# A change to a kernel

A Trainium2 kernel in Tile. Each change is traced through the code before it is run; then its result is given, and at the end why.

## The inputs

From the reference program:

~~~python
D_MODEL = 1024
BATCH = 1
SEQ = 2048
DEPTH = 1
GRID_W = 64
HEAD_DIM = 64
NA_HEADS = D_MODEL // 256
NA_WIDTH = NA_HEADS * HEAD_DIM
NA_KR_MAX = 8
NA_KC = 16
MLA_HEADS = D_MODEL // 128
MLA_NOPE = 64
MLA_ROPE = 32
MLA_V = 64
MLA_Q_RANK = 384
MLA_KV_RANK = 256
MLA_WIDTH = MLA_HEADS * MLA_V
ROPE_THETA = 10000.0
Q_BLOCK = 128
CONV_WIDTH = D_MODEL // 4
CONV_K = 3
D_MIX = NA_WIDTH + MLA_WIDTH + CONV_WIDTH
D_IN = 3 * NA_WIDTH + MLA_Q_RANK + MLA_KV_RANK + MLA_ROPE + 3 * CONV_WIDTH
OUT_GROUPS = D_MIX // HEAD_DIM
D_FF = -(-8 * D_MODEL // (3 * 256)) * 256
EPS = 1e-6
kernel_name = 'hybrid_na_mla_shortconv_encoder'
_drawn_inputs = setup_inputs
def setup_inputs(seed: int = 0) -> dict:
    key = jax.random.key(seed)
    ks = jax.random.split(key, 24)
    f32 = jnp.float32
    def dense(k, shape, fan_in, mult=1.0):
        return jax.random.normal(k, shape, f32) * (mult * fan_in ** -0.5)
    def gain(k, shape):
        return 1.0 + 0.05 * jax.random.normal(k, shape, f32)
    def small(k, shape, s):
        return s * jax.random.normal(k, shape, f32)
    L = DEPTH
    return {
        'x': jax.random.normal(ks[0], (BATCH, SEQ, D_MODEL), f32),
        'c': jax.random.normal(ks[1], (BATCH, D_MODEL), f32),
        'positions': jnp.broadcast_to(jnp.arange(SEQ, dtype=jnp.int32), (BATCH, SEQ)),
        'norm1_g': gain(ks[2], (L, D_MODEL)),
        'norm2_g': gain(ks[3], (L, D_MODEL)),
        'w_ada': dense(ks[4], (L, D_MODEL, 6 * D_MODEL), D_MODEL, 0.5),
        'b_ada': small(ks[5], (L, 6 * D_MODEL), 0.02),
        'w_in': dense(ks[6], (L, D_MODEL, D_IN), D_MODEL),
        'na_q_g': gain(ks[7], (L, HEAD_DIM)),
        'na_k_g': gain(ks[8], (L, HEAD_DIM)),
        'na_rpb': small(ks[9], (L, NA_HEADS, 2 * NA_KR_MAX - 1, 2 * NA_KC - 1), 0.05),
        'mla_q_a_g': gain(ks[10], (L, MLA_Q_RANK)),
        'mla_kv_a_g': gain(ks[11], (L, MLA_KV_RANK)),
        'mla_w_uq': dense(ks[12], (L, MLA_Q_RANK, MLA_HEADS * (MLA_NOPE + MLA_ROPE)), MLA_Q_RANK),
        'mla_w_ukv': dense(ks[13], (L, MLA_KV_RANK, MLA_HEADS * (MLA_NOPE + MLA_V)), MLA_KV_RANK),
        'mla_qn_g': gain(ks[14], (L, MLA_NOPE)),
        'mla_kn_g': gain(ks[15], (L, MLA_NOPE)),
        'mla_qr_g': gain(ks[16], (L, MLA_ROPE)),
        'mla_kr_g': gain(ks[17], (L, MLA_ROPE)),
        'conv_w': dense(ks[18], (L, CONV_K, CONV_WIDTH), CONV_K),
        'conv_b': small(ks[19], (L, CONV_WIDTH), 0.02),
        'out_norm_g': gain(ks[20], (L, D_MIX)),
        'w_out': dense(ks[21], (L, D_MIX, D_MODEL), D_MIX),
        'w_gu': dense(ks[22], (L, D_MODEL, 2 * D_FF), D_MODEL),
        'w_down': dense(ks[23], (L, D_FF, D_MODEL), D_FF),
    }
def setup_inputs(seed=0):
    import zlib
    import numpy as np
    out = dict(_drawn_inputs(seed))
    spreads = {}
    factors = {'norm1_g': 3.715,
     'norm2_g': 4.034,
     'na_q_g': 8.0,
     'na_k_g': 8.0,
     'na_rpb': 8.0,
     'mla_q_a_g': 8.0,
     'mla_kv_a_g': 5.076,
     'mla_qn_g': 8.0,
     'mla_kn_g': 8.0,
     'mla_qr_g': 8.0,
     'mla_kr_g': 8.0,
     'conv_b': 64.0,
     'out_norm_g': 4.079}
    for name, (base, spread) in spreads.items():
        noise = np.random.default_rng([zlib.crc32(name.encode()), seed]).standard_normal(out[name].shape)
        drawn = base * np.exp(spread * noise) if base else spread * noise
        out[name] = __import__('jax').numpy.asarray(drawn.astype(out[name].dtype))
    for name, factor in factors.items():
        out[name] = (out[name] * factor).astype(out[name].dtype)
    return out
~~~

## The kernel

This version passes the check below. Parts that the changes do not touch are left out, as marked.

~~~python
import math
from collections import deque
from contextlib import ExitStack
from functools import partial
import numpy as np
import concourse.bass as bass
import concourse.tile as tile
from concourse import mybir
from concourse.masks import make_identity
from concourse._compat import with_exitstack
F32 = mybir.dt.float32
F32R = mybir.dt.float32r
# ... lines 13 to 17 left out
ET = mybir.EngineType
PSUM = bass.MemoryType.PSUM
DRAM = bass.MemoryType.DRAM
P = 128
T = 2048
D = 1024
KD = D // P
CH = 512
NCH = T // CH
# ... lines 27 to 35 left out
FF = 2816
NFF = FF // P
# ... lines 38 to 55 left out
RWIN = [(0, 11), (4, 15), (12, 15), (20, 12)]
# ... lines 57 to 68 left out
def encoder_trunk(ctx: ExitStack, tc: tile.TileContext, x, cols, pos, inv, rg, ind, sel, b_ada, w_ada, w_adat, crow, w_in, w_conv3,
# ... lines 70 to 72 left out
    dma = nc.sync.dma_start
# ... lines 74 to 78 left out
    wdt = scratch([2 * FF, CH], "wdt")
# ... lines 80 to 111 left out
    with ExitStack() as c1:
# ... lines 113 to 142 left out
        def ada_load(i, f, e):
            wt = ada.tile([P, D], F32, name="wt")
            r0 = (2 * i + e) * D + f * P
            dma(wt, w_adat[r0:r0 + P])
# ... lines 147 to 156 left out
        def ada_rows(dst, c0, j):
            js = slice(j * CH, (j + 1) * CH)
            st = {}
            def load(k0):
                if k0 == 0:
                    dma(dst[:, js], b_ada[:, c0 + j * CH:c0 + (j + 1) * CH].broadcast_to([P, CH]))
                    st["acc"] = adacc.tile([P, CH], F32, name="acc")
                acc = st["acc"]
                wt = ada.tile([P, 2, CH], F32, name="wt")
                dma(wt, w_ada[k0 * P:(k0 + 2) * P, c0 + j * CH:c0 + (j + 1) * CH].rearrange("(k p) n -> p k n", p=P))
                for k in range(2):
                    ck = cact[:, k0 + k:k0 + k + 1]
                    if k0 + k == 0:
                        v.tensor_scalar(acc, wt[:, k], ck, None, ALU.mult)
                    else:
                        v.scalar_tensor_tensor(acc, wt[:, k], ck, acc, ALU.mult, ALU.add)
            def put():
                ps = bank_tp()
                pe.matmul(ps, ones_f, st["acc"], start=True, stop=True)
                v.tensor_tensor(out=dst[:, js], in0=dst[:, js], in1=ps, op=ALU.add)
            return [partial(load, k0) for k0 in range(0, KD, 2)] + [lambda: None, lambda: None, put]
# ... lines 178 to 182 left out
        def rope_tables():
# ... lines 184 to 199 left out
            v.tensor_scalar(rn, rn, MAGIC, None, ALU.subtract)
# ... lines 201 to 220 left out
        def split_w(raw, kk, n, eng=v):
# ... lines 222 to 224 left out
            eng.tensor_tensor(out=lo[:, :kk, :n], in0=raw[:, :kk, :n], in1=hi[:, :kk, :n].bitcast(F32),
                              op=ALU.subtract)
# ... lines 227 to 234 left out
        stream, loaded, split, taken = [], [], [], [0]
        def load_upto(n):
            while len(loaded) < min(n, len(stream)):
                loaded.append(load_raw(stream[len(loaded)][0]))
        def split_upto(n, eng=v):
            while len(split) < min(n, len(stream)):
                _, kk, w = stream[len(split)]
                e = g if len(split) > KD + 1 and len(split) % 2 == 0 else eng
# ... lines 243 to 249 left out
        side, slow, rare, ticks = deque(), deque(), deque(), [0]
# ... lines 251 to 261 left out
        def tok_major(ps, hT, nk, n, k, hi, lo):
            first, last = k == 0, k == nk - 1
# ... lines 264 to 266 left out
            for t in range(NTT):
                sl = slice(t * P, (t + 1) * P)
                pe.matmul(ps[t][:, :n], th[:, sl], hi, start=first, stop=False)
# ... lines 270 to 278 left out
        def proj(hT, nk, n, before=None):
# ... lines 280 to 288 left out
        def transposes(src, w):
            tp = bank_tp()
            for t in range(NTT):
                pe.transpose(out=tp[:w, t * P:(t + 1) * P], in_=src(t), identity=ident)
            return tp
        def split_scaled(tp, hi, lo, gcol, w=P):
            s.activation(hi, tp, AF.Copy, scale=gcol)
            v.scalar_tensor_tensor(lo, tp, gcol, hi.bitcast(F32), ALU.mult, ALU.subtract)
# ... lines 297 to 315 left out
        def modulate(tp, hT, f, eng, scalar=False):
# ... lines 317 to 324 left out
            eng.tensor_tensor(out=tl, in0=hf, in1=th.bitcast(F32), op=ALU.subtract)
# ... lines 326 to 374 left out
        def t_ckv(c, a, ckvT):
# ... lines 376 to 383 left out
            def flip_r():
# ... lines 385 to 388 left out
                v.tensor_tensor(out=el[:ROPE], in0=tp[:ROPE], in1=eh[:ROPE].bitcast(F32), op=ALU.subtract)
# ... lines 390 to 409 left out
        def t_nqk(c, qk):
            csl = slice(c * CH, (c + 1) * CH)
            def flip(j):
# ... lines 413 to 415 left out
                if j < 2:
# ... lines 417 to 421 left out
                    g.tensor_tensor(out=el, in0=tg, in1=eh.bitcast(F32), op=ALU.subtract)
# ... lines 423 to 438 left out
        def feat_major(ps, hT, k, hi, lo):
            first, last = k == 0, k == KD - 1
            th, tl = hT[k]
            for i in range(3):
                sl = slice(i * P, (i + 1) * P)
                pe.matmul(ps[i], hi[:, sl], th, start=first, stop=False)
# ... lines 445 to 458 left out
        def conv(c, j, ps, gc=None):
# ... lines 460 to 473 left out
            if c == NCH - 1:
# ... lines 475 to 521 left out
        def t_uq(c, a, grp):
# ... lines 523 to 532 left out
            def flip_r():
# ... lines 534 to 537 left out
                v.tensor_tensor(out=el, in0=tp, in1=eh.bitcast(F32), op=ALU.subtract)
# ... lines 539 to 562 left out
        def queue_w(parts, nk, n):
            for k0, kk in steps(nk):
                stream.append((parts(k0, kk), kk, n))
        w_cq = cols_of(w_in, 768, QR)
        for k0 in range(0, KD, 2):
            stream += [(w_cq(k0, 2), 2, QR), (w_conv(0, k0), 2, 3 * P)]
        for c in range(NCH):
# ... lines 570 to 579 left out
            if c == NCH - 1:
                queue_w(cols_of(w_ukv, CH, CH), 2, CH)
            queue_w(lambda k0, kk: w_conv(1, k0), KD, 3 * P)
            if c < NCH - 1:
# ... lines 584 to 586 left out
        with ExitStack() as c0:
            for name, n in (("tp", 1), ("mm", 7)):
                banks[name] = c0.enter_context(tc.tile_pool(name=name + "0", bufs=n, reuse_waits="tile", space=PSUM))
            with tc.manual_schedule(engines={ET.PE, ET.Activation, ET.DVE, ET.Pool, ET.SP}):
# ... lines 591 to 642 left out
        def drain():
            while side:
                tick()
        with tc.manual_schedule(engines={ET.PE, ET.SP}):
            for c in range(NCH):
                lastc = c == NCH - 1
# ... lines 649 to 654 left out
                drain()
# ... lines 656 to 664 left out
                drain()
# ... lines 666 to 669 left out
                drain()
# ... lines 671 to 673 left out
                drain()
# ... lines 675 to 694 left out
    with ExitStack() as c3:
# ... lines 696 to 716 left out
        def load_rest(h, q3):
# ... lines 718 to 721 left out
            heads[h][5] = lambda r, qc: q3[qc * len(q3) // NCH][r, qc * CH % (T // len(q3)):][:, :CH]
# ... lines 723 to 734 left out
        mla = [(h, qc) for h in range(MH) for qc in range(NCH)]
        mxs = {}
        with ExitStack() as c2:
# ... lines 738 to 756 left out
            def load_unit(r, cg):
                r0, nr = RWIN[r]
# ... lines 759 to 765 left out
                for e in range(4):
                    n = len(range(e, nr, 4))
                    dma(vt[e * wc:(e + 1) * wc, :n], rows[:, r0 + e:r0 + nr:4])
# ... lines 769 to 776 left out
            def scores(r, cg, h):
                r0, nr = RWIN[r]
# ... lines 779 to 782 left out
                for i in range(2):
                    kw = nks[i][:, h].rearrange("p (r q) -> p r q", q=GW)[:, r0:r0 + nr, c0:c0 + wc]
# ... lines 785 to 827 left out
            S1, S2 = 3, 5
            M0 = len(units) - 22
            NKA = (len(raws) - 18, len(raws) - 4)
            with tc.manual_schedule(engines={ET.SP}):
                with tc.high_priority():
                    for c in range(NCH):
# ... lines 834 to 843 left out
                for i in range(len(units) + S2):
# ... lines 845 to 859 left out
                    if 0 <= i - S1 < len(units):
                        pts[i - S1] = flip(*units[i - S1], prs.pop(i - S1))
                    w = i - S2
                    if 0 <= w < len(units) and w % 2:
                        r, cg, h = units[w]
                        values(r, cg, h // 2, (pts.pop(w - 1), pts.pop(w)))
                hds.append(mk3("hdb", 1, side="right"))
                load_head(1)
        mk = mk3
        tTa = mk4("tTa", 1)
        small = mk4("small3", 4)
        t2 = mk4("t2", 6)
        dwr = mk4("dwr", 4)
        c5 = ctx.enter_context(ExitStack())
        sqp = c5.enter_context(tc.tile_pool(name="sqp", bufs=1, reuse_waits="tile"))
        k3p = c5.enter_context(tc.tile_pool(name="k3p", bufs=1, reuse_waits="tile"))
        k3 = k3p.tile([P, T // 2], F32R, name="k3")
        for e in range(2):
            dma(k3[e * HD:e * HD + ROPE].bitcast(F32).rearrange("p (t n) -> p t n", n=P),
                krl.rearrange("p (t e n) -> p t e n", e=2, n=P)[:, :, e])
            dma(k3[e * HD + ROPE:e * HD + ROPE + 1].bitcast(F32), krh[ROPE:, :T // 2])
        q3s = tTa.tile([P, 2, T], F32R, name="q3s", tag="tl")
        load_rest(0, [q3s[:, 0]])
        acp = c5.enter_context(tc.tile_pool(name="acp", bufs=2, reuse_waits="tile"))
        pw = mk("pw", 6)
        ms = mk("ms", 1)
        mo = mk("mo", 1)
        pmi = mk("pmi", 1, space=PSUM)
        pso = mk("pso", 1, space=PSUM)
        pst = mk("pst", 2, space=PSUM)
        def tmp(dt=F32):
            return t2.tile([P, CH], dt, name="t2")
        indf = sqp.tile([P, KD * 16], F32, name="indf")
        selr = sqp.tile([48, KD * P], F32R, name="selr")
        rhl = sqp.tile([48, CH], F32R, name="rhl")
        v.memset(rhl.bitcast(F32), 0.0)
        dma(indf, ind)
        for hf in range(2):
            it = tmp()
            dma(it[:48], sel[:, hf * CH:(hf + 1) * CH])
            v.tensor_copy(selr[:, hf * CH:(hf + 1) * CH], it[:48])
        def dw_load(w, row0, k0, n, c0):
            kk = min(2, n - k0)
            raw = dwr.tile([P, 2, CH], F32, name="draw")
            dma(raw[:, :kk], w[row0 + k0 * P:row0 + (k0 + kk) * P, c0:c0 + CH].rearrange("(k p) n -> p k n", p=P))
            return raw, kk
        def wd_combos():
            hr = FF // 2
            wt = tTa.tile([P, KD, CH], F32, name="wt", tag="th")
            blocks = lambda k: [wt[:, 4 * (k % 2) + e] for e in range(4)]
            def load(k):
                for e, t in enumerate(blocks(k)):
# ... lines 912 to 926 stand in the diff
            e2 = sqp.tile([16, CH], F32, name="e2")
            g.memset(e2, EPS)
            dma(e2[4:12], s2d[:, csl])
            halves = lambda ap: ap.rearrange("(f p) n -> p f n", p=P)
            def load(f0):
                f1 = f0 + 2
                dma(mh_[:, f0:f1].bitcast(F32), halves(mixT[f0 * P:f1 * P, csl]))
            load(0)
            load(6)
            st = bank()
            raws, sqs = {}, []
            order = (0, 1, 6, 7, 2, 3, 4, 5)
            def stats():
                for e in range(4):
                    f, sq = sqs.pop(0)
                    pe.matmul(st[e * 32:e * 32 + 16], indf[:, f * 16:(f + 1) * 16], sq, start=f in order[:4],
                              stop=f in order[4:], skip_group_check=True)
            for i, f in enumerate(order):
                raw = mh_[:, f].bitcast(F32)
                raws[f] = raw
                sq = tmp()
                if c > 1:
                    g.tensor_tensor(out=sq, in0=raw, in1=raw, op=ALU.mult)
                else:
                    s.activation(sq, raw, AF.Square)
                sqs.append((f, sq))
                if i in (1, 3):
                    load(order[i + 3])
                if i % per == per - 1:
                    yield
                if i == 5:
                    stats()
            yield
            stats()
            yield
            v2 = tmp()
            for o in range(0, P, 32):
                v.scalar_tensor_tensor(v2[:16], st[o:o + 16], 1.0 / HD, v2[:16] if o else e2, ALU.mult, ALU.add)
            s.activation(e2, v2[:16], AF.Ln)
            r2 = tmp()
            s.activation(r2[:16], e2, AF.Exp, scale=-0.5)
            yield
            w2 = tmp()
            v.tensor_tensor(out=w2[:16], in0=r2[:16], in1=r2[:16], op=ALU.mult)
            v.scalar_tensor_tensor(w2[:16], w2[:16], -0.5, v2[:16], ALU.mult, ALU.mult)
            v.scalar_tensor_tensor(e2, w2[:16], 1.5, r2[:16], ALU.add, ALU.mult)
            s.activation(rhl[:16], e2, AF.Copy)
            v.tensor_tensor(out=rhl[32:], in0=e2, in1=rhl[:16].bitcast(F32), op=ALU.subtract)
            yield
            yield
            for f in range(KD):
                if f % bper == 0:
                    yield
                ps = bank()
                pe.matmul(ps, selr[:, f * P:(f + 1) * P], rhl, start=True, stop=True)
                vv = tmp()
                v.scalar_tensor_tensor(vv, raws[f], colt[:, C_ON + f:C_ON + f + 1], ps, ALU.mult, ALU.mult)
                s.activation(mh_[:, f], vv, AF.Copy)
                adders[f % 2].tensor_tensor(out=ml_[:, f], in0=vv, in1=mh_[:, f].bitcast(F32), op=ALU.subtract)
# ... lines 986 to 1016 left out
            g.tensor_tensor(out=o2, in0=o2, in1=o[:HD], op=ALU.add)
            dma(mixT[256 + h * HD:256 + (h + 1) * HD, qc * CH:(qc + 1) * CH], o2)
        def sums(u, tl, stage):
            h, qc = u
            acc = tl["acc"]
            if u == mla[-1]:
                pass
            elif stage == 0:
                g.tensor_tensor(out=acc[:, 0], in0=acc[:, 0], in1=acc[:, 1], op=ALU.add)
            elif stage == 1:
                tl["ah"] = mo.tile([P, CH], F32R, name="ah")
                s.activation(tl["ah"], acc[:, 0], AF.Copy)
            elif stage == 2:
                tl["al"] = mo.tile([P, CH], F32R, name="al")
                g.tensor_tensor(out=tl["al"], in0=acc[:, 0], in1=tl["ah"].bitcast(F32), op=ALU.subtract)
            elif stage == 3:
                tl["sp"] = pmi.tile([P, CH], F32, name="mi")
                pe.matmul(tl["sp"][:1], ones_r[:, 0:1], tl["ah"], start=True, stop=False)
                pe.matmul(tl["sp"][:1], ones_r[:, 0:1], tl["al"], start=False, stop=True)
            else:
                s2 = ms.tile([1, CH], F32, name="s2")
                s.activation(s2, tl["sp"][:1], AF.Square, scale=math.sqrt(EPS))
                dma(s2d[h:h + 1, qc * CH:(qc + 1) * CH], s2)
        def score(u, kp, st, part):
            h, qc = u
            q1, q2, k1, k2, _, q3 = heads[h]
            qsl = slice(qc * CH, (qc + 1) * CH)
            first = part == (kp % 2)
            for e in range(2):
                if part:
                    r = slice(e * HD, e * HD + ROPE + 1)
                    pe.matmul(st[:, e], k3[r, kp * P:(kp + 1) * P], q3(r, qc), start=first, stop=not first,
                              skip_group_check=True)
                else:
                    ks = slice((2 * kp + e) * P, (2 * kp + e + 1) * P)
                    pe.matmul(st[:, e], k1[:, ks], q1[:, qsl], start=first, stop=False, skip_group_check=True)
                    pe.matmul(st[:, e], k2[:, ks], q2[:, qsl], start=False, stop=not first, skip_group_check=True)
        def new_st():
            return pst.tile([P, 2, CH], F32, name="st")
        def weights(u, kp, st, tl):
            p = pw.tile([P, 2, CH], F32, name="p32")
            s.activation(p, st, AF.Exp, scale=SC)
            tl["p"][kp] = p
        def add_sums(kp, tl):
            acc, p = tl["acc"], tl["p"]
            if kp:
                a = p[0] if kp == 1 else acc
                g.tensor_tensor(out=acc[:, 0], in0=a[:, 0], in1=p[kp][:, 0], op=ALU.add)
                v.tensor_tensor(out=acc[:, 1], in0=a[:, 1], in1=p[kp][:, 1], op=ALU.add)
        for u in mla[:2]:
            put_max(u, gather_max(u))
        state = {}
# ... lines 1069 to 1075 stand in the diff
                tail = ui >= len(mla) - 2
                prev = mla[ui - 1] if ui else None
                nxt = mla[ui + 2] if u and ui + 2 < len(mla) else None
                if u:
                    h, qc = u
                    if kp == 0:
                        state[u] = dict(p={}, op=None, acc=acp.tile([P, 2, CH], F32, name="acc"))
                        if nxt:
                            mxs[nxt] = new_max()
                    if kp == 4 and qc == 0 and 0 < h < MH - 1:
                        load_head(h + 1)
                    tl = state[u]
                    if kp == 4 and qc == 0 and h < MH - 1:
                        load_rest(h + 1, [q3s[:, (h + 1) % 2]] if h + 1 < MH - 1 else
                                  [dwr.tile([P, 2 * CH], F32R, name="q3", tag="draw") for _ in range(2)])
                    sts = [new_st()]
                    score(u, kp, sts[0], 0)
                    if n == 20:
                        s.preload_act_table_set("natural_log_exp_and_others")
                    if nxt:
                        max_step(*nxt, kp, mxs[nxt])
                    score(u, kp, sts[0], 1)
                    weights(u, kp, sts[0], tl)
                    sts.append(new_st())
                    score(u, kp + 1, sts[1], 1)
                if n and n - 2 < nslots:
                    add_sums((n - 1) % NP, state[mla[(n - 1) // NP]])
                if tail and u:
                    next(side, None)
                if n and n - 2 < nslots:
                    pu, pk = mla[(n - 2) // NP], (n - 2) % NP
                    ptl = state[pu]
                    if pk == 0:
                        ptl["op"] = pso.tile([P, CH], F32, name="op")
                    pv(pu, pk, ptl)
                    pv(pu, pk + 1, ptl)
                    if pk == NP - 2:
                        finish(pu, ptl)
                if u:
                    if nxt:
                        max_step(*nxt, kp + 1, mxs[nxt])
                    add_sums(kp, tl)
                    score(u, kp + 1, sts[1], 0)
                    weights(u, kp + 1, sts[1], tl)
                    if kp == 0 and ui + 1 < len(mla) and mla[ui + 1] in mxs:
                        m4 = gather_max(mla[ui + 1])
                    if kp == 2 and m4 is not None:
                        put_max(mla[ui + 1], m4)
                        m4 = None
                if n >= 16 and kp >= 4:
                    next(combos, None)
                if prev and kp == 4:
                    join(prev, state[prev])
                if prev:
                    for stage, at in enumerate((0, 2, 2, 4, 4)):
                        if kp == at:
# ... lines 1132 to 1149 left out
    egp = c5.enter_context(tc.tile_pool(name="egp", bufs=2, reuse_waits="tile"))
    PAIRS = NCH // 2
    KH = KD // 2
    NK = NFF // 2
# ... lines 1154 to 1164 left out
    stream, loaded, units, done = [], list(pre), [], []
    def item(raws, load, prep, n):
        stream.append((raws, load, prep))
        units.extend((len(stream) - 1, e) for e in range(n))
    def unit_split(raw, e):
# ... lines 1170 to 1172 left out
        v.tensor_tensor(out=w[:, 1], in0=raw[:, e], in1=w[:, 0].bitcast(F32), op=ALU.subtract)
        return w
    ORDER = ("B11", "T2", "B21", "T3", "T1", "T4", "B22")
    LEFT = ("A11", "S2", "A12", "S3", "S1", "A22", "S4")
# ... lines 1177 to 1181 left out
                c0 = u * FF + (j * NK + f) * P
                dma(raw[:, :, j * P:(j + 1) * P],
                    w_gu[kh * KH * P:(kh + 1) * KH * P, c0:c0 + P].rearrange("(k p) n -> p k n", p=P))
            raws.append(raw)
        return {"raw": raws}
    def gate_prep(st, e):
        r0, r1 = st["raw"]
        blocks = {"B11": r0[:, :, :P], "B12": r0[:, :, P:], "B21": r1[:, :, :P], "B22": r1[:, :, P:]}
        name = ORDER[e]
        def comb(out, a, b, op):
            t = t2.tile([P, KH, P], F32, name="t2")
            g.tensor_tensor(out=t, in0=a, in1=b, op=op)
            st[out] = t
        if name == "T2":
            comb("T1", blocks["B12"], blocks["B11"], ALU.subtract)
            comb("T2", blocks["B22"], st["T1"], ALU.subtract)
        elif name == "T3":
            comb("T3", blocks["B22"], blocks["B12"], ALU.subtract)
        elif name == "T4":
            comb("T4", blocks["B21"], st["T2"], ALU.subtract)
        src = blocks.get(name)
        if src is None:
            src = st[name]
        w = wsp.tile([P, 2, KH, P], F32R, name="whl")
        s.activation(w[:, 0], src, AF.Copy)
        v.tensor_tensor(out=w[:, 1], in0=src, in1=w[:, 0].bitcast(F32), op=ALU.subtract)
        return w
    def down_rows(name):
        if name[0] == "B":
            return w_down, (int(name[1]) - 1) * NK * P, (int(name[2]) - 1) * CH
        return wdt, (int(name[1]) - 1) * NK * P, 0
    act_row = lambda p, op: (p * 7 + LEFT.index(op)) * NK * P
    for c in range(NCH):
        for half in range(2):
            for k0 in range(0, KD, 2):
                item(1, partial(dw_load, w_out, 0, k0, KD, half * CH), unit_split, 2)
    for p in range(PAIRS):
        for f in range(NK):
            if f or p:
                for u in range(2):
                    item(2, partial(gate_load, f, u), gate_prep, 7)
            else:
                for u in range(2):
                    item(2, partial(gate_load, f, u), gate_prep, 0)
                i = len(stream) - 2
                units.extend((i + u, e) for es in (range(3), range(3, 7)) for u in range(2) for e in es)
        for op, name in zip(LEFT, ORDER):
            w, r0, c0 = down_rows(name)
            for k0 in range(0, NK, 2):
                item(1, partial(dw_load, actd, act_row(p, op), k0, NK, 0), unit_split, 0)
                item(1, partial(dw_load, w, r0, k0, NK, c0), unit_split, 0)
# ... lines 1233 to 1244 stand in the diff
            j += 1
        while len(loaded) < min(j, len(stream)):
            loaded.append(stream[len(loaded)][1]())
        while len(done) < min(i + 4, len(units)):
            k, e = units[len(done)]
            if k >= len(loaded):
                break
            done.append(stream[k][2](loaded[k], e))
        return done[i]
    def step(side, n=1):
        for _ in range(n):
            for gen in side:
                next(gen, None)
    def drain(side):
        for gen in side:
            for _ in gen:
                pass
    def three(ps, th, tl, wh, wl, first, last):
        pe.matmul(ps, th, wh, start=first, stop=False, skip_group_check=True)
        pe.matmul(ps, th, wl, start=False, stop=False, skip_group_check=True)
        pe.matmul(ps, tl, wh, start=False, stop=last, skip_group_check=True)
    pending = []
    def stores():
        while pending:
            dma(*pending.pop(0))
    def tokens(c, t):
        return slice(c * CH + t * P, c * CH + (t + 1) * P)
    def last_sums(acc, u):
        yield
        sp = bank()
        for e in range(2):
            pe.matmul(sp[:1], ones_f[:, 0:1], acc[:, e], start=e == 0, stop=e == 1)
        t = tmp()
        s.activation(t[:1], sp[:1], AF.Square, scale=math.sqrt(EPS))
        dma(s2d[u[0]:u[0] + 1, u[1] * CH:(u[1] + 1) * CH], t[:1])
    def out_proj(c, lhs, side, x1=None):
        for half in range(2):
            hs = slice(half * CH, (half + 1) * CH)
            ps = [bank() for _ in range(NTT)]
            xs = []
            for k in range(KD):
                w = unit_next()
                if k == 2:
                    stores()
                if k == 3:
                    for t in range(NTT):
                        xx = xsp.tile([P, CH], F32, name="xs") if x1 is None else x1[:, t, hs]
                        dma(xx, x[tokens(c, t), hs])
                        xs.append(xx)
                th, tl = lhs[k]
                for t in range(NTT):
                    sl = slice(t * P, (t + 1) * P)
# ... lines 1297 to 1303 stand in the diff
                    s.activation(eg, xs[t], AF.Square, accum_out=ss2[:, t, half:half + 1])
                pending.append((x1d[tokens(c, t), hs], xs[t]))
        drain(side)
    def norm2(x1, h):
        yield
        ss = small.tile([P, NTT, 2], F32, name="ss3")
        for t in range(NTT):
            for hf in range(2):
                s.activation(tmp(), x1[:, t, hf * CH:(hf + 1) * CH], AF.Square, accum_out=ss[:, t, hf:hf + 1])
            if t % 2:
                yield
        s1 = small.tile([P, NTT], F32, name="s13")
        v.reduce_sum(s1, ss, axis=AX.X)
        rs = small.tile([P, NTT], F32, name="rs3")
        rstd(rs, s1, NTT, 1.0 / D)
        yield
        for t in range(NTT):
            v.tensor_scalar(x1[:, t], x1[:, t], rs[:, t:t + 1], None, ALU.mult)
        yield
        yield
        for f in range(KD):
            yield
            tp = bank()
            for t in range(NTT):
                pe.transpose(out=tp[:, t * P:(t + 1) * P], in_=x1[:, t, f * P:(f + 1) * P], identity=ident)
            s.activation(h[:, f], tp, AF.Identity, scale=a2[:, f:f + 1], bias=b2[:, f:f + 1])
    def norm2_later():
        s1 = small.tile([P, NTT], F32, name="s12", bufs=1)
        v.reduce_sum(s1, ss2, axis=AX.X)
        rstd(rs2, s1, NTT, 1.0 / D)
        def load(i, half):
            xa = n2.tile([P, CH], F32, name="xa")
            dma(xa, x1d[tokens(2, i), half * CH:(half + 1) * CH])
            return xa
        def flip(i, half, xa):
            tp = bank()
            for j in range(KH):
                pe.transpose(out=tp[:, j * P:(j + 1) * P], in_=xa[:, j * P:(j + 1) * P], identity=ident)
            h = n2.tile([P, KH, P], F32, name="h2")
            for j in range(KH):
                f = half * KH + j
                s.activation(h[:, j], tp[:, j * P:(j + 1) * P], AF.Identity, scale=a2[:, f:f + 1], bias=b2[:, f:f + 1])
            return h
        for i in range(2 * NTT):
            if i < NTT:
                rs = rs2[:, i:i + 1]
            else:
                ss = small.tile([P, 2], F32, name="ss4")
                rs = small.tile([P, 1], F32, name="rs4")
                for half in range(2):
                    xa = load(i, half)
                    yield
                    s.activation(bank(), xa, AF.Square, accum_out=ss[:, half:half + 1])
                s1 = small.tile([P, 1], F32, name="s14")
                v.tensor_tensor(out=s1, in0=ss[:, 0:1], in1=ss[:, 1:2], op=ALU.add)
                rstd(rs, s1, 1, 1.0 / D)
                yield
            for half in range(2):
                xa = load(i, half)
                yield
                v.tensor_scalar(xa, xa, rs, None, ALU.mult)
                if i < NTT:
                    yield
                h = flip(i, half, xa)
                yield
                dma(h2d[half * CH:(half + 1) * CH, tokens(2, i)].rearrange("(j p) n -> p j n", p=P), h)
    PLACE = {"A11": "th", "S2": "tl", "A12": "q1", "S3": "m0", "S1": "m1", "A22": "q0", "S4": "q2"}
    def block(name):
        return blk.tile([P, KD, CH], F32, name=name)
    def hi_lo(S, op):
        if op not in S:
# ... lines 1375 to 1384 stand in the diff
            put(S, "A12", k, h0[:, KH + k])
            yield
            t = tmp()
            g.tensor_tensor(out=t, in0=h1[:, k], in1=h1[:, KH + k], op=ALU.add)
            g.tensor_tensor(out=t, in0=t, in1=h0[:, k], op=ALU.subtract)
            put(S, "S2", k, t)
            s4.append(ev.tile([P, CH], F32, name="ev"))
            g.tensor_tensor(out=s4[k], in0=h0[:, KH + k], in1=t, op=ALU.subtract)
            yield
    def first_late(S, s4, h0, h1):
        for k in range(KH):
            t = tmp()
            (g if k % 2 else v).tensor_tensor(out=t, in0=h0[:, k], in1=h1[:, k], op=ALU.subtract)
            put(S, "S3", k, t)
            yield
        a22 = []
        for k in range(KH):
            t = tmp()
            (g if k % 2 else v).tensor_tensor(out=t, in0=h1[:, k], in1=h1[:, KH + k], op=ALU.add)
            put(S, "S1", k, t)
            t = xsp.tile([P, CH], F32, name="xs")
            s.activation(t, h1[:, KH + k], AF.Copy)
            a22.append(t)
            yield
        for k in range(KH):
            put(S, "A22", k, a22[k])
            if k % 2:
                yield
        for k in range(KH):
            put(S, "S4", k, s4[k])
            if k % 2:
                yield
    def operands(p, S):
        for k in range(KH):
            a = []
            for i in range(2):
                for j in range(2):
                    t = tmp()
                    f, c = j * KH + k, 2 * p + i
                    dma(t, h2d[f * P:(f + 1) * P, c * CH:(c + 1) * CH])
                    a.append(t)
# ... lines 1426 to 1450 stand in the diff
            for k in range(KH):
                th, tl = d[:, 0, k], d[:, 1, k]
                pe.matmul(ps, w[:, 0, k], th, start=first and k == 0, stop=False, skip_group_check=True)
                pe.matmul(ps, w[:, 0, k], tl, start=False, stop=False, skip_group_check=True)
# ... lines 1455 to 1478 stand in the diff
        after(1, 1, u3)
        prod(b, "A22", False)
        v.tensor_tensor(out=p1, in0=p1, in1=b, op=ALU.add)
        after(1, 0, p1)
        step(side)
        prod(c, "S4", False)
        v.tensor_tensor(out=u2, in0=u2, in1=c, op=ALU.add)
        after(0, 1, u2)
    def gate_up(p, f, S, side):
        gates, outs = {}, {}
        def gate(i, j, t):
            if (i, j) == (0, 0):
                gates[i, j] = ev.tile([P, CH], F32, name="ev")
            else:
                gates[i, j] = t
            s.activation(gates[i, j], t, AF.Silu)
        def up(i, j, t):
# ... lines 1496 to 1506 stand in the diff
        for _ in sets[1]:
            pass
        a11, a12, a21, a22 = outs[0, 0], outs[0, 1], outs[1, 0], outs[1, 1]
        def out(op, t):
            r0 = act_row(p, op) + f * P
            pending.append((actd[r0:r0 + P, :], t))
        def comb(op, x0, x1, kind, eng):
            t = xsp.tile([P, CH], F32, name="xs")
            eng.tensor_tensor(out=t, in0=x0, in1=x1, op=kind)
            out(op, t)
            return t
        out("A11", a11)
        out("A22", a22)
        comb("S3", a11, a21, ALU.subtract, v)
        t = comb("S1", a21, a22, ALU.add, g)
        t = comb("S2", t, a11, ALU.subtract, v)
        out("A12", a12)
        comb("S4", a12, t, ALU.subtract, v)
    def down(p, side):
        pool = {n: [dnp.tile([P, CH], F32, name=f"{n}{t}") for t in range(NTT)] for n in ("p1", "u2", "u3")}
        p1, u2, u3 = pool["p1"], pool["u2"], pool["u3"]
        four = lambda: [bank() for _ in range(NTT)]
        xs = []
        jobs = deque()
        def prod(ps, first, at=None, end=False):
# ... lines 1532 to 1537 stand in the diff
                    continue
                ks = ((k - 1, *held), (k, a, w)) if end and k == NK - 1 else ((k, a, w),)
                for t in range(NTT):
# ... lines 1541 to 1548 stand in the diff
                        xx = xsp.tile([P, CH], F32, name="xs")
                        dma(xx, x1d[tokens(2 * p + i, t), j * CH:(j + 1) * CH])
                        xs.append(xx)
                        if (i, j) == (0, 1):
                            v.tensor_tensor(out=u2[t], in0=u2[t], in1=g2b[:, CH:], op=ALU.mult)
                            g.tensor_tensor(out=xx, in0=xx, in1=u2[t], op=ALU.add)
                step(side)
        def put_out(t, i, j, e, src, eng):
            v.tensor_tensor(out=e[t], in0=src[t], in1=g2b[:, j * CH:(j + 1) * CH], op=ALU.mult)
            xx = xs.pop(0)
            eng.tensor_tensor(out=xx, in0=xx, in1=e[t], op=ALU.add)
            pending.append((out[tokens(2 * p + i, t), j * CH:(j + 1) * CH], xx))
        def leave(dst, x0, ps, i=None, j=None):
            def one(t):
                v.tensor_tensor(out=dst[t], in0=x0[t], in1=ps[t], op=ALU.add)
                if i is not None:
                    put_out(t, i, j, dst, dst, g)
            jobs.extend(partial(one, t) for t in range(NTT))
        last = p == PAIRS - 1
        a = four()
        prod(a, True)
        for t in range(NTT):
            s.activation(p1[t], a[t], AF.Copy)
        b = four()
        prod(b, True)
        leave(u2, p1, b)
        prod(a, False, (0, 0))
        jobs.extend(partial(put_out, t, 0, 0, u3, a, g) for t in range(NTT))
        prod(b, False)
        leave(u3, p1, b)
        c = four()
        prod(c, True, (1, 1))
        leave(u3, u3, c, 1, 1)
        prod(b, False, (1, 0))
        leave(p1, p1, b, 1, 0)
        prod(c, False, (0, 1), last)
        for t in range(NTT):
            put_out(t, 0, 1, u2, c, v if last and t % 2 else g)
        drain(side)
    with tc.manual_schedule(engines={ET.PE, ET.SP}):
        mTs = {0: mT}
        def mix(c):
            mTs[c] = []
            alloc = lambda n: (tTa if c % 2 == 0 else blk).tile([P, KD, CH], F32R, name=n if c % 2 == 0 else f"m{'hl'.index(n[1])}")
            return mix_in(c, alloc, bank, mTs[c], (v, g), 2, 2)
        S = {}
        x1a = block("q0").rearrange("p (t h) n -> p t (h n)", h=2)
        out_proj(0, mTs[0], [last_sums(last_acc, mla[-1]), mix(1)], x1a)
        x1b = block("q1").rearrange("p (t h) n -> p t (h n)", h=2)
        h0 = block("q2")
        out_proj(1, mTs[1], [norm2(x1a, h0), mix(2)], x1b)
        h1 = block("q0")
# ... lines 1601 to 1603 left out
        for p in range(PAIRS):
            with ExitStack() as cg:
                ev = cg.enter_context(tc.tile_pool(name=f"ev{p}", bufs=10, reuse_waits="tile"))
                side, early = [], []
                if p == 0:
                    n2 = cg.enter_context(tc.tile_pool(name="n2", bufs=1, reuse_waits="tile"))
                    out_proj(3, mTs[3], [first_early(S, s4, h0, h1)])
                    side, early = [norm2_later()], [first_late(S, s4, h0, h1)]
                for f in range(NK):
                    gate_up(p, f, S, early if f + p == 0 else side)
                drain(side)
            with ExitStack() as cd:
                dnp = cd.enter_context(tc.tile_pool(name=f"dn{p}", bufs=1, reuse_waits="tile"))
                S = {}
                down(p, [] if p == PAIRS - 1 else [operands(p + 1, S)])
                stores()
# ... lines 1620 to 1622 left out
def _bias_tables(rpb):
    rows = T // GW
    outs = []
    for rc in range(3):
        rgi = (0, 1, 3)[rc]
        for cc in range(3):
            cgi = (0, 1, 3)[cc]
            r0, nr = RWIN[rgi]
# ... lines 1631 to 1633 left out
            rk = np.arange(nr)[None, None, :, None] + r0
# ... lines 1635 to 1693 left out
~~~

## The check

Each version is built for the chip and then run in the instruction-level simulator with its race detector on. The run must end, and the outputs must be finite and agree with the reference within bounds. A version can fail by a data race, a semaphore race, a deadlock, NaN or inf, wrong values, a read of memory that it has not written, or a refusal by the build. The simulator fills memory that was never written with NaN and refuses most reads of bytes that still belong to an earlier tile. Tile gives a tile its slot at its first write; tiles of one tag take their slots in the order in which the code first writes them, while other ready work may be reordered; a deadlock over slots is found when the kernel is built.

## Change 1, to the kernel above

~~~diff
--- before.py
+++ after.py
@@ -912,15 +912,20 @@
                     r0 = (e // 2) * hr + k * P
                     dma(t, w_down[r0:r0 + P, (e % 2) * CH:(e % 2 + 1) * CH])
             load(0)
+            late = None
             for k in range(NFF // 2):
-                if k + 1 < NFF // 2:
-                    load(k + 1)
                 b11, b12, b21, b22 = blocks(k)
                 for i, (o, x0, x1) in enumerate(((b11, b12, b11), (b12, b22, b12), (b22, b22, b11), (b21, b21, b22))):
                     yield
+                    if late:
+                        dma(*late)
+                    if i == 1 and k + 1 < NFF // 2:
+                        load(k + 1)
                     g.tensor_tensor(out=o, in0=x0, in1=x1, op=ALU.subtract)
                     r0 = (0, 2, 1, 3)[i] * hr + k * P
-                    dma(wdt[r0:r0 + P, :], o)
+                    late = wdt[r0:r0 + P, :], o
+            yield
+            dma(*late)
         def mix_in(c, pool, bank, res, adders, per, bper):
             csl = slice(c * CH, (c + 1) * CH)
             mh_, ml_ = pool("th"), pool("tl")
@@ -1069,7 +1074,7 @@
         combos = wd_combos()
         m4 = None
         nslots = len(mla) * NP
-        with tc.manual_schedule(engines={ET.PE, ET.Activation, ET.DVE, ET.Pool}):
+        with tc.manual_schedule(engines={ET.PE, ET.Activation, ET.DVE, ET.Pool, ET.SP}):
             for n in range(0, nslots + 6, 2):
                 ui, kp = n // NP, n % NP
                 u = mla[ui] if n < nslots else None
@@ -1233,12 +1238,11 @@
                 i = len(stream)
                 units.extend((i - 2 + k, e) for e in range(min(2, NK - k0)) for k in range(2))
     taken = [0]
-    AHEAD = 3
     def unit_next():
         i = taken[0]
         taken[0] += 1
         li = units[i][0]
-        room = AHEAD
+        room = 5 if stream[li][0] == 1 else 3
         j = li + 1
         while j < len(stream) and room >= stream[j][0]:
             room -= stream[j][0]
@@ -1297,7 +1301,7 @@
                     three(ps[t], th[:, sl], tl[:, sl], w[:, 0], w[:, 1], k == 0, k == KD - 1)
                 step(side)
             for t in range(NTT):
-                eg = tmp() if c == NCH - 1 else egp.tile([P, CH], F32, name="eg")
+                eg = n2.tile([P, CH], F32, name=("xa", "h2")[t % 2]) if c == NCH - 1 else egp.tile([P, CH], F32, name="eg")
                 v.tensor_tensor(out=eg, in0=ps[t], in1=g1b[:, hs], op=ALU.mult)
                 g.tensor_tensor(out=xs[t], in0=xs[t], in1=eg, op=ALU.add)
                 if c == 2:
@@ -1375,10 +1379,10 @@
             name = PLACE[op]
             S[op] = (tTa if name in ("th", "tl") else blk).tile([P, 2, KH, CH], F32R, name=name)
         return S[op]
-    def put(S, op, k, src):
+    def put(S, op, k, src, eng=v):
         d = hi_lo(S, op)
         s.activation(d[:, 0, k], src, AF.Copy)
-        v.tensor_tensor(out=d[:, 1, k], in0=src, in1=d[:, 0, k].bitcast(F32), op=ALU.subtract)
+        eng.tensor_tensor(out=d[:, 1, k], in0=src, in1=d[:, 0, k].bitcast(F32), op=ALU.subtract)
     def first_early(S, s4, h0, h1):
         for k in range(KH):
             put(S, "A11", k, h0[:, k])
@@ -1426,25 +1430,25 @@
             a11, a12, a21, a22 = a
             for _ in range(4):
                 yield
-            put(S, "A11", k, a11)
-            put(S, "A12", k, a12)
+            put(S, "A11", k, a11, g)
+            put(S, "A12", k, a12, g)
             yield
-            put(S, "A22", k, a22)
+            put(S, "A22", k, a22, g)
             g.tensor_tensor(out=a22, in0=a21, in1=a22, op=ALU.add)
             yield
-            put(S, "S1", k, a22)
+            put(S, "S1", k, a22, g)
             g.tensor_tensor(out=a21, in0=a11, in1=a21, op=ALU.subtract)
             yield
-            put(S, "S3", k, a21)
+            put(S, "S3", k, a21, g)
             g.tensor_tensor(out=a22, in0=a22, in1=a11, op=ALU.subtract)
             yield
-            put(S, "S2", k, a22)
+            put(S, "S2", k, a22, g)
             g.tensor_tensor(out=a12, in0=a12, in1=a22, op=ALU.subtract)
             yield
-            put(S, "S4", k, a12)
+            put(S, "S4", k, a12, g)
             for _ in range(4):
                 yield
-    def gate_set(S, after, side, lead):
+    def gate_set(S, after, side, lead=(0, 1, 0)):
         def prod(ps, op, first):
             w = unit_next()
             d = hi_lo(S, op)
@@ -1455,24 +1459,22 @@
                 pe.matmul(ps, w[:, 1, k], th, start=False, stop=k == KH - 1, skip_group_check=True)
         a = bank()
         prod(a, "A11", True)
-        if lead:
-            step(side, 2)
         p1 = ev.tile([P, CH], F32, name="ev")
         s.activation(p1, a, AF.Copy)
+        step(side, lead[0])
         b = bank()
         prod(b, "S2", True)
         u2 = ev.tile([P, CH], F32, name="ev")
         v.tensor_tensor(out=u2, in0=p1, in1=b, op=ALU.add)
-        step(side, 2 if lead else 1)
+        step(side, lead[1])
         prod(a, "A12", False)
         after(0, 0, a)
-        if lead:
-            step(side, 2)
+        step(side, lead[2])
         yield
         prod(b, "S3", False)
         u3 = ev.tile([P, CH], F32, name="ev")
         v.tensor_tensor(out=u3, in0=p1, in1=b, op=ALU.add)
-        step(side)
+        step(side, lead[3] if len(lead) > 3 else 1)
         c = bank()
         prod(c, "S1", True)
         v.tensor_tensor(out=u3, in0=u3, in1=c, op=ALU.add)
@@ -1496,11 +1498,13 @@
             sg = gates[i, j]
             (v if (i, j) == (0, 0) else g).tensor_tensor(out=sg, in0=sg, in1=t, op=ALU.mult)
             outs[i, j] = sg
-        sets = [gate_set(S, gate, side, f + p == 0), gate_set(S, up, side, f + p == 0)]
         if f + p == 0:
+            sets = [gate_set(S, gate, side, (1, 1, 1, 9)), gate_set(S, up, side, (1, 2, 2))]
             next(sets[0])
             next(sets[1])
-            drain(early)
+            step(side, 2)
+        else:
+            sets = [gate_set(S, gate, side), gate_set(S, up, side)]
         for _ in sets[0]:
             pass
         stores()
@@ -1532,6 +1536,8 @@
             for k in range(NK):
                 if jobs and k:
                     jobs.popleft()()
+                if k == (4 if first and not at else 6):
+                    stores()
                 a, w = unit_next(), unit_next()
                 if end and k == NK - 2:
                     held = a, w
@@ -1541,8 +1547,6 @@
                     sl = slice(t * P, (t + 1) * P)
                     for kk, a, w in ks:
                         three(ps[t], a[:, 0, sl], a[:, 1, sl], w[:, 0], w[:, 1], first and kk == 0, kk == NK - 1)
-                if k == (1 if first and not at else 6):
-                    stores()
                 if k == 8 and at:
                     i, j = at
                     for t in range(NTT):
~~~

### Trace

**Step 1. The hunks.**
- `wd_combos`: each store is held one step in `late`. `load(k + 1)` moves to `i == 1`, and a final `yield` and `dma` are added. It touches `wt` (tag "th") and `wdt`.
- The attention loop's `manual_schedule` gains `ET.SP`.
- `unit_next`: room is 5 for one-raw items and 3 otherwise. It touches the tiles of `dwr`.
- `out_proj`, last chunk: `eg` comes from `n2`, tags "xa" and "h2".
- `put` gains `eng`; `operands` passes `g`.
- `gate_set`: `lead` becomes step counts, and `drain(early)` becomes counted steps.
- `down`: `stores()` moves before `unit_next`, at k==4 in place of k==1 in first products without `at`, and stays at 6 elsewhere.

**Step 2. Do late stores still carry the right bytes?** Trip k=0:
- i=0 computes b11 and sets `late`. i=1 issues the b11 store, then `load(1)` into blocks 4..7, then b12.
- k=1, i=0 stores b21 of k=0. At i=1 b11 is stored, then `load(2)` overwrites blocks 0..3, whose four stores are all issued.
- Within a trip each op writes a different block (b11, b12, b22, b21), so a held block is not overwritten.
- k=10 loads nothing, because `k + 1 < NFF // 2` is false. Its last store follows the added yield.

**Step 3. Is that last store ever reached?** There are 45 yields, so 46 calls are needed. NP is 8 (16 key tiles in pairs) and `nslots` is 256. `n >= 16 and kp >= 4` gives two calls per unit for units 2..31, so 60, plus one at n=260. Call 46 falls in unit 24. The tail, where `side` is stepped, begins at unit 30.

**Step 4. Can in-order SP lock the attention loop?** A lock needs a DMA that waits for an instruction written later.
- `load_head(h + 1)` stands at kp==4, qc==0. `pv` of the previous head ended at kp==0 (pk=6 and 7), and its scores earlier.
- `load_rest` writes half `(h+1) % 2` of `q3s`, last read by head h-1, which is finished. Head 7 takes two of `dwr`'s four slots.
- The `sums` and `finish` stores read tiles written before them. The combos loads follow the stores they replace.

Every printed wait goes backward in code order. `gather_max`, `put_max` and the lines that fill `pre` are left out, so nothing is claimed of them.

**Step 5. Does room 5 overfill `dwr`?** In `out_proj`, item li plus five is six raws. If gate raws and `dw_load` share four slots, item li+5 waits for item li+1. That item's second split is unit i+3 when i is the item's first unit, written in the same call after the loads. A split needs a weight tile freed by an earlier matmul, and DVE and ACT are not behind SP. The xs loads at k==3 and the stores at k==2 follow on SP. The matmuls that free the weight tiles need weights and `lhs` tiles written before them, and banks, and the banks are freed by evacuations whose xs were loaded in the half before. So SP pauses but the chain ends.

At the `down` start, item 8 waits for A2's second split, unit 10, prepared at take 7. That needs unit 4's matmul, at k=2. None of these needs the stores at k==4.

**Step 6. Are `actd` rows written before the deeper loads read them?** Rows of f=10 are still in `pending` when `down` begins. A11 with k0=10 is item 10 of that op. `j` ends at li+6, so indices up to li+5 load.
- k=0,1: li is 0,1, so up to item 6.
- k=2,3: li is 2,3, so up to item 8, which covers f=8 and 9. Row f=9 was flushed by `stores()` inside `gate_up` at f=10.
- k=4: `stores()` comes first, then li=4 loads item 9, and li=5 loads item 10.

The store precedes the load by one call. Had it stayed after the k==4 takes, this would fail; the line `if k == (4 if first and not at else 6)` stands before `unit_next()` and closes it. RAW order through DRAM is then Tile's.

**Step 7. Pool reuse behind those stores.** `ev{p}` closes and `dn{p}` opens with stores of `ev` tiles still pending. The first write to a `dnp` tile is `p1`, after the k=10 matmuls. The stores are queued at k==4, and matmuls k=0..3 need no `dnp` tile.

At k==6 all four jobs have been popped at k=1..4, and the xs loads stand at k==8, after the flush.

**Step 8. Are all operands put before `prod` reads them at f=0?** `first_late` puts S3 in calls 1..4, S1 in 5..8, A22 in 9 and 10, and S4 in 11 and 12.
- Set 0 first part: 1+1+1, reaching 3. Set 1: 1+2+2, reaching 8. `step(side, 2)` reaches 10.
- `prod(b, "S3")` finds S3 whole. `lead[3]` = 9 reaches 19, past the end.
- S1, A22 and S4 follow, complete. Extra steps meet `next(gen, None)`.

In `gate_set` the default (0,1,0) reproduces the former single step, and set 1 falls to 1 after S3.

**Step 9. `ev` slots with s4 still held.** Four s4, set 0's p1, u2 and gate (0,0), and set 1's p1 and u2 make nine. Set 0's u3 is the tenth, and `bufs=10`. The nine steps come next and release s4 before set 1's u3. It fits exactly.

**Step 10. `t2` slots, six.** T1 and T2 of both gate items are four. T3 of item 0, prepared at take 3, is the fifth. One short-lived `tmp` of `first_late` makes six. T1 of item 0 is split at take 4, before T4 is made at take 5. The a22 copies in `xsp` coexist with out_proj's four pending xs just as under `drain(early)`, since `stores()` follows set 0 in both orders; the count needed is unchanged.

**Step 11. `eg` from `n2`.** `n2` is bound before `out_proj(3, ...)` and other chunks do not evaluate it. "h2" is [P, 4, 128] later and [P, 512] here, 2 KiB each. With bufs=1, t=2 waits for the add of t=0, which needs an xs loaded at k==3. No wait goes forward.

**Step 12. `put` on Pool.** Source and destination are SBUF tiles, so the Trainium skill's GPSIMD page rule against PSUM operands is kept. The next Pool op overwrites a22 only after the split read it; Tile orders both that and the ACT copy.

**Step 13. Weighing.** No fault is found. The riskiest new access is the load of `actd` rows for f=10, closed by `stores()` at k==4 ahead of `unit_next()`. Next is the tenth `ev` tile, which fits. What remains open is the left-out preloading under in-order SP. The forecast is a pass.

Verdict before the run: it passes the check (chance of passing: 83 in 100).

### Result

The version passed the check. It also gave the right result on a Trainium2 chip.

## Why change 1 passed

A near version produced NaN or inf:

~~~text
NonfiniteError: actd_13852 has 65536 nan elements, 100%
~~~

From that version to this one:

~~~diff
--- before.py
+++ after.py
@@ -1537,4 +1537,6 @@
                 if jobs and k:
                     jobs.popleft()()
+                if k == (4 if first and not at else 6):
+                    stores()
                 a, w = unit_next(), unit_next()
                 if end and k == NK - 2:
@@ -1546,6 +1548,4 @@
                     for kk, a, w in ks:
                         three(ps[t], a[:, 0, sl], a[:, 1, sl], w[:, 0], w[:, 1], first and kk == 0, kk == NK - 1)
-                if k == (4 if first and not at else 6):
-                    stores()
                 if k == 8 and at:
                     i, j = at
~~~

The likeliest place to break is the deeper preload `room = 5 if stream[li][0] == 1 else 3`. With one-raw items it loads up to item li+5. `down` alternates `actd` and weight items, so item 10 holds the `actd` rows of f=10. The k=4 step of the first product takes units of items 4 and 5, and the second take loads item 10. Those rows are still in `pending` when `down` starts, because `gate_up` calls `stores()` before it appends its own outputs. Here `if k == (4 if first and not at else 6)` with `stores()` stands before `a, w = unit_next(), unit_next()`, so the write is issued before the load.

In the near version the same test stood after the matmuls, so the read of the f=10 rows was traced before their write. Its message reports 65536 NaN elements of `actd_13852`, and one row block is 128 × 512 = 65536; it is likely this A11 block, since the message does not name the rows. The earlier kernel had room 3, so item 10 waited for item 7 at k=6, after its flush at k==1. The rule, that DRAM never written reads as NaN, comes from the checker, and the order comes from the code.

The trace in hindsight. The forecast was right. Step 6 decided it: it recounts as item 10 loaded by li=5 in the second take of k=4, and it foretold the near version: "Had it stayed after the k==4 takes, this would fail". Recounted: 45 yields with call 46 in unit 24, twelve yields in `first_late` against 10 and then 19 steps, and ten `ev` tiles against `bufs=10`. Step 4 rested on left-out lines and said so; step 5 assumed how many weight tiles and banks exist, and step 10 took the `xsp` count as unchanged. The pass settles for the build the doubts about in-order SP, `dwr`, `ev` and `t2` slots.

To carry over. When a change deepens a preload that reads DRAM rows whose stores wait in a deferred list, find the exact take that first loads the last deferred rows, and check that the flush is written before that take, not merely in the same loop trip.
